# A change to a kernel

A Trainium2 kernel in raw Bass. Each change is traced through the code before it is run; then its result is given, and at the end why.

## The inputs

From the reference program:

~~~python
D_MODEL = 1024
BATCH = 1
SEQ = 256
DEPTH = 2
DEC_BATCH = 8
DEC_SEQ = 1
PAST_LEN = 256
PAGE_SIZE = 128
F32 = jnp.float32
EPS = 1e-6
POOL_WIDTH = D_MODEL // 4
POOL_GROUPS = 4
POOL_GROUP_WIDTH = POOL_WIDTH // POOL_GROUPS
POOL_WINDOWS = (2, 4, 8, 16)
POOL_PREV = max(POOL_WINDOWS) - 1
DIFF_HEADS = 4
DIFF_HEAD_DIM = D_MODEL // 16
DIFF_V_DIM = 2 * DIFF_HEAD_DIM
QK_WIDTH = DIFF_HEADS * 2 * DIFF_HEAD_DIM
ATTN_WIDTH = DIFF_HEADS * DIFF_V_DIM
Q_BLOCK = 128
SSM_WIDTH = D_MODEL // 4
SSM_GROUP_CH = 16
SSM_GROUPS = SSM_WIDTH // SSM_GROUP_CH
SSM_STATE = 64
DT_MIN = 0.001
DT_MAX = 0.1
IN_WIDTH = POOL_WIDTH + 2 * QK_WIDTH + ATTN_WIDTH + SSM_WIDTH
MIX_WIDTH = POOL_WIDTH + ATTN_WIDTH + SSM_WIDTH
NUM_BUCKETS = 32
MAX_EXACT = NUM_BUCKETS // 2
MAX_DISTANCE = 128
N_EXPERTS = 64
TOP_K = 8
N_EXPERT_GROUPS = 8
TOPK_GROUPS = 4
D_EXPERT = D_MODEL // 4
D_SHARED = D_EXPERT
ROUTED_SCALE = 2.5
kernel_name = 'hybrid_pool_diffattn_s5_moe_step'
~~~

The reference program's inputs, by name, type and shape:

~~~text
x_prompt: float32 [1, 256, 1024]
x_sample: float32 [8, 1, 1024]
cache_k: float32 [21, 2, 128, 4, 128]
cache_v: float32 [21, 2, 128, 4, 128]
state_pool: float32 [8, 2, 15, 256]
state_ssm_re: float32 [8, 2, 16, 64]
state_ssm_im: float32 [8, 2, 16, 64]
page_table: int32 [8, 2]
c_prompt: float32 [1, 1024]
c_sample: float32 [8, 1024]
rel_bias: float32 [32, 4]
w_ada: float32 [2, 1024, 6144]
b_ada: float32 [2, 6144]
norm1_g: float32 [2, 1024]
norm2_g: float32 [2, 1024]
final_g: float32 [1024]
w_in: float32 [2, 1024, 2048]
w_out: float32 [2, 1024, 1024]
pool_w: float32 [2, 4, 64, 64]
pool_scale: float32 [2, 256]
lam_q1: float32 [2, 64]
lam_k1: float32 [2, 64]
lam_q2: float32 [2, 64]
lam_k2: float32 [2, 64]
subln_g: float32 [2, 128]
ssm_a_re: float32 [2, 16, 64]
ssm_a_im: float32 [2, 16, 64]
ssm_log_dt: float32 [2, 16]
ssm_b_re: float32 [2, 16, 64, 16]
ssm_b_im: float32 [2, 16, 64, 16]
ssm_c_re: float32 [2, 16, 16, 64]
ssm_c_im: float32 [2, 16, 16, 64]
ssm_d: float32 [2, 256]
glu_w: float32 [2, 256, 256]
glu_b: float32 [2, 256]
router_w: float32 [2, 1024, 64]
router_bias: float32 [2, 64]
exp_w_gate: float32 [2, 64, 1024, 256]
exp_w_up: float32 [2, 64, 1024, 256]
exp_w_down: float32 [2, 64, 256, 1024]
shared_w_gate: float32 [2, 1024, 256]
shared_w_up: float32 [2, 1024, 256]
shared_w_down: float32 [2, 256, 1024]
~~~

## The kernel

This version passes the check below. Parts that the changes do not touch are left out, as marked.

~~~python
import math
import numpy as np
import concourse.bass as bass
from concourse import mybir
F32 = mybir.dt.float32
I32 = mybir.dt.int32
U32 = mybir.dt.uint32
ACT = mybir.ActivationFunctionType
ALU = mybir.AluOpType
AX = mybir.AxisListType
P = 128
D = 1024
KD = D // P
DEPTH = 2
# ... lines 15 to 17 left out
NC = 1 + NS
EPS = 1e-6
POOL_W, HEADS, HD, VD = 256, 4, 64, 128
# ... lines 21 to 25 left out
ORDER = [C_U, C_U + 1, *range(C_U)]
SG, SN, SCH = 16, 64, 16
# ... lines 28 to 31 left out
NE, TOPK, NG, TOPG = 64, 8, 8, 4
PG = NE // NG
assert TOPK == 8 and PG == 8
SCALE_R = 2.5
SEG = 2048
# ... lines 37 to 53 stand in the diff
assert NE // 2 == SPARE == 32
# ... lines 55 to 57 left out
assert sorted(STEPS) == list(range(BLOCKS))
NSTEP = len(STEPS)
NRAW, NDOWN, NX, NY = 5, 4, 8, 4
# ... lines 61 to 67 stand in the diff
PARAMS_STEP, PREP_STEP = 16, 40
TOP = 16384
PAD = 4096
assert BLOCKS * B < TOP and T * TOPK < PAD
# ... lines 72 to 93 left out
K_FIRST = K_BEFORE + P
# ... lines 95 to 137 left out
class Signal:
    def __init__(self, sem, per_layer, first=0):
        self.sem, self.per_layer, self.first = sem, per_layer, first
    def by(self, layer, k):
        return layer * self.per_layer + self.first + k
# ... lines 143 to 146 left out
        self.eng, self.sem, self.made = eng, sem, 0
# ... lines 148 to 155 left out
def program(nc, a, out):
# ... lines 157 to 166 left out
    def sem(name):
        return keep(nc.semaphore(name))
    def sig(name, per_layer):
        return Signal(sem(name), per_layer)
# ... lines 171 to 176 left out
    narrow = sb("narrow", [P, 2, SEG])
# ... lines 178 to 182 left out
    rowsP = sb("rowsP", [P, 4, 512])
# ... lines 184 to 194 left out
    modT = sb("modT", [P, 48, NC])
# ... lines 196 to 220 left out
    ps = keep(nc.psum_tensor("ps", [P, 8, 512], F32))
# ... lines 222 to 245 left out
    modrow_late = placed("modrow_late", "cosT", 0, [P, 4, 512], F32)
# ... lines 247 to 288 left out
    raw = [placed(f"raw{n}", of, first, [P, 2, SEG], F32) for n, (of, first) in enumerate(raw_at)]
    raw[2] = wide[:, 0]
# ... lines 291 to 338 left out
    narrow_loaded = [sem("narrow_loaded0"), sem("narrow_loaded1")]
# ... lines 340 to 347 left out
    cb_copied = sig("cb_copied", 2)
# ... lines 349 to 360 stand in the diff
    sd_ready = sig("sd_ready", 2)
# ... lines 362 to 426 left out
    gu_made = sig("gu_made", NSTEP)
# ... lines 428 to 455 left out
        return x_gathered[n % NX].sem, x_gathered[n % NX].by(layer, 16 * (n // NX + 1))
# ... lines 457 to 472 stand in the diff
        eng.dma_start(late_par[:, :], a["late_par"][layer]).then_inc(params_late.sem, 16)
    @block.sync
    def _(sp):
# ... lines 476 to 479 left out
        def half_block(t):
            return t.rearrange("p (k n) -> p k n", k=KD // 2)
        def block_columns(w, s, j):
            return w[:, 512 * s:512 * s + 512].rearrange("(k p) n -> p k n", p=P)[:, 4 * j:4 * j + 4]
# ... lines 484 to 495 stand in the diff
            for j in range(2):
                if f == 0:
                    sp.dma_start(seg(wide[:, 0, j]), columns(win, ORDER[2 * j] // 2)).then_inc(wide_loaded[0], 16)
                elif f < WIDE_IN:
                    first = ORDER[4 * f] * P
                    assert ORDER[4 * f:4 * f + 4] == list(range(ORDER[4 * f], ORDER[4 * f] + 4))
                    src = win[:, first:first + 512].rearrange("(k p) n -> p k n", p=P)[:, 4 * j:4 * j + 4]
                    sp.dma_start(half_block(wide[:, f % 2, j]), src).then_inc(wide_loaded[f % 2], 16)
# ... lines 504 to 547 stand in the diff
            wait_wide(layer, WIDE_SHARED)
            for j, name in enumerate(("shared_w_gate", "shared_w_up")):
# ... lines 550 to 556 left out
            def gate_up(p, freed, value):
                e = expert_of(p)
                sp.wait_ge(freed.sem, freed.by(layer, value))
                sp.dma_start(raw[p % NRAW][:, :, :].rearrange("p j m -> p (j m)"), gate_up_rows[e])\
# ... lines 561 to 566 left out
            def gate_up_again(o, value):
                p = 2 * o + 1
                e, far = NE * layer + paired(o, 2, NE - 1), paired(o, 3, 1)
                sp.wait_ge(gu_made.sem, gu_made.by(layer, value))
                sp.dma_start(raw[p % NRAW][:, :, :].rearrange("p j m -> p (j m)"), gate_up_rows[e], cond=far)\
                    .then_inc(spare_raw.sem, 16)
            def down_again(o, value):
                p = 2 * o + 1
                e, far = NE * layer + paired(o, 2, NE - 1), paired(o, 3, 1)
                sp.wait_ge(down_made.sem, down_made.by(layer, value))
# ... lines 577 to 583 stand in the diff
            sp.dma_start(narrow[:, 1].rearrange("p (k n) -> p k n", k=2),
                         a["shared_w_down"][layer].rearrange("(k p) n -> p k n", p=P)).then_inc(narrow_loaded[1], 16)
# ... lines 586 to 596 left out
            def parts(g):
                scattered(PARTS_AFTER[g])
                if g == 0:
                    sp.wait_ge(gu_made.sem, gu_made.by(layer, STEP_OF_RAW[1] + 1))
                elif g == 1:
                    sp.wait_ge(down_made.sem, down_made.by(layer, STEP_OF_DOWN[1] + 1))
                elif g == 2:
# ... lines 604 to 636 stand in the diff
                    elif PLACE[n - 1] + NDOWN < NE:
# ... lines 638 to 655 left out
    @block.gpsimd
    def _(pool):
# ... lines 658 to 680 left out
        for layer in range(DEPTH):
# ... lines 682 to 684 left out
            def load_v(b):
# ... lines 686 to 692 stand in the diff
            gp.memset(ue[:, :, 0:PREV], 0.0)
            chain(gp.tensor_copy(ue[:, :, PREV:], projT[:, C_POOL:C_POOL + 2, 0:NP_]))
            inv = cst[:, K_INV:K_INV + 2 * NP_].rearrange("p (c t) -> p c t", c=2)
            source = ue
            L = PREV + NP_
            for n, w in enumerate(WINDOWS):
                dest = (win_a, win_b)[n % 2]
                lo, s = w - 1, w // 2
                chain(gp.tensor_tensor(dest[:, :, lo:L], source[:, :, lo:L], source[:, :, lo - s:L - s], ALU.add))
                rows_, c = slice(64 * (n % 2), 64 * (n % 2) + 64), n // 2
                chain(gp.tensor_tensor(pooled[rows_, c, 0:NP_], dest[rows_, c, PREV:], inv[rows_, c, :], ALU.mult))
                source = dest
# ... lines 705 to 779 left out
    @block.tensor
    def _(pe):
# ... lines 782 to 788 left out
        for k in range(KD):
            ins = turn(ps[:, 4, NC * k:NC * k + NC], xrows[0:NC, 3, P * k:P * k + P], NC)
# ... lines 791 to 799 left out
        def warm(bank, n):
            for _ in range(n):
                mm(ps[:, bank, 0:NP_], ones, cst[:, 0:NP_], start=True, stop=True, skip_group_check=True)
        def sum_square(bank, parts, layer, k, done):
            pe.wait_ge(parts.sem, parts.by(layer, k + 1))
            ins = mm(ps[:, bank, 0:T], ones, hT[:, k, :], start=k == 0, stop=k == KD - 1, skip_group_check=True)
            if k == KD - 1:
                ins.then_inc(done, 1)
        def sum_squares(bank, parts, layer, done):
# ... lines 809 to 820 stand in the diff
                pe.wait_ge(*wide_at(layer, f))
                w = wide[:, f % 2]
            seg = w.rearrange("p j (k n) -> p (j k) n", k=KD // 2)
            for n in range(KD // 4):
# ... lines 825 to 849 stand in the diff
        def turn_mid(layer, bank):
            pe.wait_ge(params_early.sem, params_early.by(layer, 16))
            pe.wait_ge(rows_copied.sem, rows_copied.by(layer, 1))
            turn(ps[:, bank, 0:P], hrow[:, :], P).then_inc(rows_turned.sem, 1)
# ... lines 854 to 862 left out
        ada(0, 0, 0)
# ... lines 864 to 873 left out
        ada(0, 1, 1)
        ada_turn(0, 0, 2, 0)
        turn_mid(0, 7)
        ada_rest(0)
        for layer in range(DEPTH):
            def W(s, k=1):
                pe.wait_ge(s.sem, s.by(layer, k))
            warm(5, 7 if layer > 0 else 4)
            def drive(p):
                if p >= 1:
                    W(bu_used, p)
                for j in range(2):
                    c = 2 * p + j
                    rows_ = slice(32 * (c % 4), 32 * (c % 4) + 32)
# ... lines 888 to 919 left out
            def turn_rows(c0, t, bank):
                for h in range(HEADS):
                    ins = turn(ps[:, bank, P * h:P * h + P], projT[:, c0 + h, P * t:P * t + P], P)
                ins.then_inc(rows_made.sem, 1)
            def turn_samples(c0, n, bank):
                for k in range(n):
                    ins = turn(ps[0:NS, bank, P * k:P * k + P], projT[:, c0 + k, NP_:T], P)
                ins.then_inc(rows_made.sem, 1)
            for i, c in enumerate(ORDER):
# ... lines 929 to 933 left out
                if f == 0:
                    w, first = wide[:, 0, i // 2 % 2].rearrange("p (k n) -> p k n", k=KD), P * (i % 2)
                else:
                    w, first = wide[:, f % 2, :, :].rearrange("p j (k n) -> p (j k) n", k=KD // 2), P * (i % 4)
                for k in range(KD):
                    if i == 0:
                        W(h_ready, 1 + k)
# ... lines 941 to 953 stand in the diff
# ... lines 954 to 979 left out
                elif i == 12:
                    drive(3)
                    W(pool_mixed, 2)
# ... lines 983 to 989 stand in the diff
# ... lines 990 to 1009 left out
            for b in range(NS):
# ... lines 1011 to 1023 left out
                elif b == 2:
                    W(rows_out, 9)
                    ada(layer, ADA_ATTN, 0)
                elif b == 3:
                    ada(layer, ADA_ATTN + 1, 1)
                elif b == 4:
                    W(glu_gate)
                    ada_turn(layer, ADA_ATTN, 4, 256)
                elif b == 5:
                    ada(layer, ADA_ATTN + 2, 5)
# ... lines 1034 to 1038 left out
            def scores(n):
# ... lines 1040 to 1043 left out
                for m in range(2):
                    rows_ = slice(HD * m, HD * m + HD)
                    ins = mm(ps[:, 2 - 2 * i + m, 0:keys], projT[rows_, C_Q + h, P * i:P * i + P],
                             projT[rows_, C_K + h, 0:keys], start=True, stop=True, skip_group_check=True)
# ... lines 1048 to 1056 stand in the diff
            for g in range(PAGES):
# ... lines 1058 to 1071 left out
            def out_part(c, ks):
                s = c // 2
                w = (wide[:, WIDE_OUT % 2, 0] if s == 0 else narrow[:, (s - 1) % 2]).rearrange("p (k n) -> p k n", k=KD)
# ... lines 1075 to 1082 left out
            def prompt_values(h):
# ... lines 1084 to 1086 left out
                mm(ps[:, 4, 0:NP_], rowsP[:, 2, P * h:P * h + P], sbuf_wT[:, h % 2, 0, :],
                   start=True, stop=False)
                mm(ps[:, 4, P:NP_], rowsP[:, 3, P * h:P * h + P], sbuf_wT[:, h % 2, 1, P:NP_],
                   start=False, stop=True).then_inc(pv_made.sem, 1)
            for n in range(2 * HEADS):
# ... lines 1092 to 1100 left out
                    ins = turn(ps[:, 6, P * t:P * t + P], sbuf_w[:, n % 2, P * t:P * t + P], P)
# ... lines 1102 to 1126 stand in the diff
                    out_part(1, out_order[2:4])
# ... lines 1128 to 1137 left out
            for h in range(HEADS):
                ins = mm(ps[32 * h:32 * h + 32, 4, 0:T], ones[:, 0:32], osq[:, h, :], start=True, stop=True,
# ... lines 1140 to 1146 stand in the diff
            for h in range(HEADS):
                mm(ps[:, SPREAD_BANK[h], 0:T], ones[32 * h:32 * h + 1, :], oroot[32 * h:32 * h + 1, :], start=True, stop=True,
                   skip_group_check=True, tile_position=(32 * h, 0)).then_inc(o_spread.sem, 1)
            for c in range(4):
# ... lines 1151 to 1157 stand in the diff
            warm(7, 6)
# ... lines 1159 to 1195 left out
            for t in range(3):
                n = P if t < 2 else NS
                W(picks_ready, t + 1)
                for k in range(TOPK):
                    for h in range(2):
                        ins = mm(ps[64 * h:64 * h + 64, 6, 256:256 + BLOCKS], pick_a[t][0:n, k, :], pick_b[0:n, t, k, :],
# ... lines 1202 to 1208 stand in the diff
                if c >= 3:
# ... lines 1210 to 1213 left out
            def gate_up(n):
                W(x_turned, n + 1)
                pe.wait_ge(*raw_at_step(layer, n))
                w = raw[PLACE[n] % NRAW][:, :, :].rearrange("p j m -> p (j m)").rearrange("p (k s c) -> p k s c", k=KD, s=2)
# ... lines 1218 to 1221 left out
                ins.then_inc(gu_made.sem, 1)
# ... lines 1223 to 1241 left out
            for n in range(NSTEP):
# ... lines 1243 to 1246 left out
                if n == PREP_STEP and layer + 1 < DEPTH:
                    turn_first(layer + 1)
                if n == PREP_STEP + 3 and layer + 1 < DEPTH:
                    turn_mid(layer + 1, 7)
# ... lines 1251 to 1259 stand in the diff
                W(y_summed, t + 1)
# ... lines 1261 to 1289 left out
    @block.scalar
    def _(se):
        act_ = nc.scalar.activation
        chain = Links(se, alink)
        se.wait_ge(cond_loaded, 16 * 3)
        act_(xrows[0:NC, 3, :], xrows[0:NC, 3, :], ACT.Silu).then_inc(start_silu, 1)
        early_parameters(se, 0)
        quarter, epsilon = sm[:, 0:1], sm[:, 1:2]
        def square(parts, done, layer):
            for k in range(KD):
# ... lines 1300 to 1311 stand in the diff
                rows_ = slice(SN * h, SN * h + SN)
                ins = act_(sp_[rows_, 0, :], dtall[rows_, :].rearrange("p (k g) -> p g k", g=2)[:, h, :], ACT.Exp)
            ins.then_inc(dt_ready.sem, 1)
        def prepare_more(layer):
            se.wait_ge(mag_in.sem, mag_in.by(layer, 1))
            act_(sp_[:, 2, :], sp_[:, 1, :], ACT.Exp).then_inc(mag_ready.sem, 1)
        def prepare_lam(layer):
            se.wait_ge(lam_sums.sem, lam_sums.by(layer, 1))
            act_(sm[:, 4:6], sm[:, 2:4], ACT.Exp).then_inc(lam_exp.sem, 1)
        def prepare_sin(layer):
            se.wait_ge(angle_ready.sem, angle_ready.by(layer, 1))
# ... lines 1323 to 1325 left out
        def root(bank):
            act_(rstd[:, :], ps[:, bank, 0:T], ACT.Sqrt, bias=epsilon, scale=1.0 / D).then_inc(sd_ready.sem, 1)
        def shift(layer, first, c0):
            for k in range(KD):
                se.wait_ge(h_scaled.sem, h_scaled.by(layer, first + k + 1))
                act_(hT[:, k, 0:NP_], hT[:, k, 0:NP_], ACT.Identity, bias=modT[:, c0 + k, 0:1]).then_inc(h_ready.sem, 1)
        def sines(layer, p):
            se.wait_ge(angle_ready.sem, angle_ready.by(layer, 2 + p))
# ... lines 1334 to 1339 left out
        ada_copy(0, 0, 0)
        for h in range(HEADS):
            se.wait_ge(start_ready, KD + h + 2)
            act_(skews[:, h, 0:PAST + 1], ps[:, 4 + h, 0:PAST + 1], ACT.Copy).then_inc(start_copied_a, 1)
        prepare_more(0)
        prepare_sin(0)
        ada_copy(0, 1, 1)
        se.wait_ge(sumsq.sem, sumsq.by(0, 1))
        root(3)
        for q in range(2, ADA_FIRST):
            ada_copy(0, q, q % 2)
        sines(0, 0)
# ... lines 1352 to 1361 stand in the diff
            shift(layer, 0, 0)
            rows_to = [(rowsP[:, 0, :], ps[:, 7, :]), (rowsP[:, 1, :], ps[:, 7, :]), (rowsS[:, 0:512], ps[0:NS, 0, :]),
                       (rowsP[:, 2, :], ps[:, 7, :]), (rowsP[:, 3, :], ps[:, 1, :]), (rowsS[:, 512:1024], ps[0:NS, 0, :]),
                       (rowsS[:, 1024:1536], ps[0:NS, 7, :]), (rowsS[:, 1536:1792], ps[0:NS, 1, 0:256]),
                       (poolrow[:, :], ps[0:PREV, 0, 0:256])]
            def copy_rows(n):
                W(rows_made, n + 1)
                act_(rows_to[n][0], rows_to[n][1], ACT.Copy).then_inc(rows_out.sem, 1)
# ... lines 1370 to 1380 stand in the diff
                    sines(layer, 1)
                if i == 1:
                    W(b_turned)
                    act_(bbT[:, :, :, :].rearrange("p a b c -> p (a b c)"), ps[:, 7, :], ACT.Copy).then_inc(cb_copied.sem, 1)
# ... lines 1385 to 1388 left out
                elif i in (9, 10):
                    n = i - 9
                    W(pool_made, n + 1)
                    act_(mixT[:, n, :], ps[:, 7, 0:T], ACT.Copy, scale=pT[:, R_PS + n:R_PS + n + 1]).then_inc(pool_mixed.sem, 1)
                elif i == 12:
                    sines(layer, 3)
                    se.wait_ge(cache_stored, layer + 1)
# ... lines 1396 to 1401 left out
            act_(strow[0:2 * SC, 0, :], ps[0:2 * SC, 6, 0:P], ACT.Copy)
            act_(strow[:, 1, :], ps[:, 6, P:2 * P], ACT.Copy).then_inc(st_copied.sem, 1)
# ... lines 1404 to 1407 left out
                ins = act_(gv[:, c, :], ps[:, 4 + c, 0:T], ACT.Sigmoid, bias=pT[:, R_GB + c:R_GB + c + 1])
# ... lines 1409 to 1421 stand in the diff
                for m in range(2):
# ... lines 1423 to 1426 left out
            def turned(n):
# ... lines 1428 to 1431 left out
                act_(sbuf_wT[:, h % 2, 0:i + 1, P * i:P * i + P],
                     ps[:, 6, 0:P * (i + 1)].rearrange("p (t q) -> p t q", t=i + 1), ACT.Copy)\
# ... lines 1434 to 1436 left out
            def copy_values(h):
                W(pv_made, h + 1)
                act_(oT[:, h, 0:NP_], ps[:, 4, 0:NP_], ACT.Copy).then_inc(pv_copied.sem, 1)
# ... lines 1440 to 1444 left out
            for n in range(2 * HEADS):
# ... lines 1446 to 1453 left out
                if n == 1:
                    ada_copy(layer, WIDE_ADA - 2, 7)
# ... lines 1456 to 1464 stand in the diff
            square_values(HEADS - 1)
# ... lines 1466 to 1479 left out
            for t in range(3):
                n = P if t < 2 else NS
                for g in range(2):
                    W(htok_made, 2 * t + g + 1)
                    act_(htok[0:n, t, :].rearrange("p (h e k j) -> p e h j k", h=2, e=2, k=KD)[:, g],
                         ps[0:n, (4, 7)[g], :].rearrange("p (h j k) -> p h j k", h=2, k=KD), ACT.Copy).then_inc(htok_copied.sem, 1)
            W(sh_made, 1)
            act_(act_sh[:, :, :], ps[:, 0:2, 0:T], ACT.Silu).then_inc(sh_silu.sem, 1)
            se.wait_ge(cache_stored, layer + 2)
            for c in range(KD):
                W(sh_down, c + 1)
                bank = (4, 5, 7)[c % 3]
                act_(shared_p[:, c, :], ps[:, bank, 0:NP_], ACT.Copy, scale=modT[:, 40 + c, 0:1])
                act_(shared_s[:, c, :], ps[:, bank, NP_:T], ACT.Copy).then_inc(sh_copied.sem, 1)
            for n in range(NSTEP):
                W(gu_made, n + 1)
                act_(silu[:, n % 2, :], ps[:, 2 + n % 2, 0:128], ACT.Silu).then_inc(silu_ready.sem, 1)
                if layer + 1 < DEPTH and n == PREP_STEP + 2:
                    prepare_exp(layer + 1)
                elif layer + 1 < DEPTH and n == PREP_STEP + 4:
                    prepare_more(layer + 1)
# ... lines 1501 to 1510 stand in the diff
        root(0)
        yrows = projT[:, :, :].rearrange("p a b -> p (a b)")[:, 0:3 * D].rearrange("p (a b) -> p a b", a=3)
        for t in range(3):
            n = P if t < 2 else NS
            se.wait_ge(last["turned"], t + 1)
            for g in range(2):
                act_(yrows[0:n, t, 512 * g:512 * g + 512], ps[0:n, 1 + 2 * t + g, :], ACT.Copy).then_inc(last["copied"], 1)
    @block.vector
    def _(dve):
        v = nc.vector
        ts, tt, stt, cp = v.tensor_scalar, v.tensor_tensor, v.scalar_tensor_tensor, v.tensor_copy
# ... lines 1522 to 1527 left out
        def norm_scale(A, B, done):
# ... lines 1529 to 1534 left out
            chain(tt(hs_, hs_, A[:, :, 1:NC], ALU.mult))
            tt(hs_, hs_, B[:, :, 1:NC], ALU.add)
            for k in range(KD):
                stt(hT[:, k, 0:NP_], xT[:, k, 0:NP_], A[:, k, 0:1], rstd[:, 0:NP_], ALU.mult, ALU.mult).then_inc(done, 1)
        S = lambda n: sp_[:, n, :]
        def scale_of_norm(n, c, r):
            chain(ts(scA[:, n], modT[:, c:c + 8, :], 1.0, None, ALU.add))
            chain(tt(scA[:, n], scA[:, n], pT[:, r:r + 8].unsqueeze(2).to_broadcast([P, KD, NC]), ALU.mult))
# ... lines 1543 to 1612 left out
        def prepare_lam(layer):
            dve.wait_ge(lam_exp.sem, lam_exp.by(layer, 1))
            chain(tt(sm[:, 6:7], sm[:, 5:6], sm[:, 4:5], ALU.subtract))
# ... lines 1616 to 1623 stand in the diff
        tcol = cst[:, K_T:K_T + NP_]
# ... lines 1625 to 1643 left out
        cp(condT[:, :, 0:NC], ps[:, 4, 0:KD * NC].rearrange("p (a b) -> p a b", a=KD)).then_inc(start_vector, 1)
# ... lines 1645 to 1665 left out
        for layer in range(DEPTH):
            def W(s, k=1):
                dve.wait_ge(s.sem, s.by(layer, k))
            if layer > 0:
                norm_root(layer, 1)
            norm_scale(scA[:, 0], modT[:, 0:8, :], h_scaled.sem)
# ... lines 1672 to 1720 left out
            def pool_samples():
# ... lines 1722 to 1725 left out
                for n, w in enumerate(WINDOWS):
                    rows_, c = slice(64 * (n % 2), 64 * (n % 2) + 64), n // 2
                    ins = v.tensor_reduce(pooled[rows_, c, NP_:T], ueS[rows_, c, :, PREV + 1 - w:], AX.X, ALU.add)
                chain(ins)
                for n, w in enumerate(WINDOWS):
                    rows_, c = slice(64 * (n % 2), 64 * (n % 2) + 64), n // 2
# ... lines 1732 to 1812 left out
            for n in range(2 * HEADS):
# ... lines 1814 to 1816 left out
                if n == 6:
                    W(dec_o_turned)
# ... lines 1819 to 1825 stand in the diff
            scale_of_norm(1, 32, R_N2)
# ... lines 1827 to 1834 left out
            for c in range(KD):
                W(out_made, c + 1)
                g = modT[:, 16 + c, :]
                tt(sm[:, 32 + 8 * (c % 2):40 + 8 * (c % 2)], ps[:, OUT_BANK[c % 4], NP_:T], g[:, 1:NC], ALU.mult)
# ... lines 1839 to 1842 left out
            norm_scale(scA[:, 1], modT[:, 24:32, :], h_scaled.sem)
# ... lines 1844 to 1850 left out
                cp(ytok[n % NY][:, :], ps[:, 5 + n % 2, :]).then_inc(y_copied.sem, 1)
# ... lines 1852 to 1858 stand in the diff
            W(scores_turned)
# ... lines 1860 to 1912 left out
            first = pairs_of(cst[:, K_FIRST:K_FIRST + NE])
# ... lines 1914 to 2020 left out
            for n in range(NSTEP):
# ... lines 2022 to 2029 left out
                if n == 0:
                    W(sh_copied, KD)
                    tt(xT[:, :, 0:NP_], xT[:, :, 0:NP_], shared_p, ALU.add).then_inc(sh_added.sem, 1)
                    chain(tt(shared_s, shared_s, modT[:, 40:48, 1:NC], ALU.mult))
# ... lines 2034 to 2041 left out
                if layer + 1 < DEPTH and n == PREP_STEP + 1:
                    prepare_first(layer + 1)
                elif layer + 1 < DEPTH and n == PREP_STEP + 3:
                    prepare_angle(layer + 1)
                elif layer + 1 < DEPTH and n == PREP_STEP + 5:
                    prepare_mid(layer + 1)
                elif layer + 1 < DEPTH and n == PREP_STEP + 7:
                    prepare_bc(layer + 1)
                elif layer + 1 < DEPTH and n == PREP_STEP + 8:
# ... lines 2051 to 2066 stand in the diff
                    tt(xT[:, :, NP_:T], xT[:, :, NP_:T], tmp, ALU.add).then_inc(sam_added.sem, 1)
            for c in range(KD):
                W(moe_turned, c + 1)
                stt(xT[:, c, 0:NP_], ps[:, c, 0:NP_], modT[:, 40 + c, 0:1], xT[:, c, 0:NP_], ALU.mult, ALU.add).then_inc(x_part.sem, 1)
# ... lines 2071 to 2085 left out
def in_moving_order(gate, up):
    both = np.stack([np.asarray(w).reshape(DEPTH, NE, P, KD, P, 2) for w in (gate, up)])
    return both.transpose(1, 2, 3, 4, 6, 0, 5).reshape(DEPTH, NE, P, 2 * SEG)
def first_blocks(w):
    cut = np.asarray(w)[:, :, 0:512 * ADA_FIRST].reshape(DEPTH, KD, P, ADA_FIRST, 512)
    return cut.transpose(0, 3, 2, 1, 4).reshape(DEPTH, ADA_FIRST, P, KD * 512)
# ... lines 2092 to 2120 left out
    arrays, ins = {}, {}
# ... lines 2122 to 2128 left out
        ins[name] = nc.dram_tensor(f"in_{name}", x.shape, mybir.dt.from_np(x.dtype), kind="ExternalInput").ap()
# ... lines 2130 to 2133 left out
~~~

## The check

Each version is built for the chip and then run in the instruction-level simulator with its race detector on. The run must end, and the outputs must be finite and agree with the reference within bounds. A version can fail by a data race, a semaphore race, a deadlock, NaN or inf, wrong values, a read of memory that it has not written, or a refusal by the build. The simulator fills memory that was never written with NaN and refuses most reads of bytes that still belong to an earlier tile.

## Change 1, to the kernel above

~~~diff
--- before.py
+++ after.py
@@ -37,17 +37,25 @@
 ADA_SEGS, IN_SEGS, OUT_SEGS = 6 * D // 256, IN_W // 256, D // 256
 WIDE_ADA, WIDE_IN = ADA_SEGS // 2, IN_SEGS // 2
 ADA_FIRST = 4
-ADA_IN = {ADA_FIRST: 5, ADA_FIRST + 1: 8, ADA_FIRST + 2: 11}
-ADA_ATTN = ADA_FIRST + len(ADA_IN)
+ADA_IN = [{0: (1, 0), 2: (0, 4), 4: (1, 1), 6: (0, 5), 8: (1, 2), 10: (0, 6), 12: (1, 3)},
+          {5: (1, 4), 8: (1, 5), 11: (1, 6)}]
+ADA_ATTN = ADA_FIRST + 3
 ADA_RING = ADA_ATTN + 1
-ADA_LOAD = {ADA_FIRST: 1, ADA_FIRST + 1: 2, ADA_FIRST + 2: 3, ADA_FIRST + 3: 4}
+ADA_ORDER = [(0, q) for q in range(ADA_FIRST)]
+for layer_, blocks_ in enumerate(ADA_IN):
+    ADA_ORDER += list(blocks_.values()) + [(layer_, q) for q in range(ADA_ATTN, WIDE_ADA)]
+ADA_AT = {block: n + 1 for n, block in enumerate(ADA_ORDER)}
+assert sorted(ADA_ORDER) == [(layer_, q) for layer_ in range(DEPTH) for q in range(WIDE_ADA)]
+NARROW_AT = [{block: n for n, block in enumerate([*ADA_IN[layer_].values(), (layer_, ADA_ATTN)])} for layer_ in range(DEPTH)]
+NARROW_LOAD = [{0: [(1, 0)], 1: [(0, 4), (1, 1)], 2: [(0, 5), (1, 2)], 3: [(0, 6), (1, 3)], 4: [(0, ADA_ATTN)]},
+               {1: [(1, 4)], 2: [(1, 5)], 3: [(1, 6)], 4: [(1, ADA_ATTN)]}]
 WIDE_OUT = WIDE_IN + WIDE_ADA - ADA_RING
 WIDE_SHARED = WIDE_OUT + 1
 WIDE_FILLS = WIDE_SHARED + 1
-NARROW_OUT = 2 * (ADA_RING - ADA_FIRST)
-NARROW_SHARED = NARROW_OUT + OUT_SEGS - 1
-NARROW_FILLS = NARROW_SHARED + 1
-assert WIDE_FILLS % 2 == 0 and NARROW_FILLS % 2 == 0
+NARROW_OUT = [2 * len(blocks_) for blocks_ in NARROW_AT]
+NARROW_SHARED = [n + OUT_SEGS - 1 for n in NARROW_OUT]
+NARROW_FIRST = [0, NARROW_SHARED[0] + 1]
+assert WIDE_FILLS % 2 == 0 and NARROW_FIRST[1] % 2 == 0
 B = 64
 SPARE = T * TOPK // (B + 1)
 BLOCKS = NE + SPARE
@@ -61,7 +69,7 @@
 STEP_OF_RAW = [max(n for n in range(NSTEP) if PLACE[n] % NRAW == r) for r in range(NRAW)]
 STEP_OF_DOWN = [max(n for n in range(NSTEP) if PLACE[n] % NDOWN == r) for r in range(NDOWN)]
 assert STEP_OF_RAW == [90, 92, 93, 95, 89] and STEP_OF_DOWN == [90, 92, 93, 95]
-EARLY_RAW = [[1, 2, 3, 4], [4, 0, 2, 3]]
+EARLY_RAW = [1, 2, 3, 4]
 assert NRAW < 2 * FIXED_PAIRS
 PARTS_AFTER = [min(NSTEP - TOPK + 2 * g + 1, NSTEP - 2) for g in range(TOPK // 2)]
 OUT_BANK, SPREAD_BANK = [5, 7, 0, 1], [2, 3, 4, 6]
@@ -349,12 +357,9 @@
     dt_ready, mag_ready, lam_exp = sig("params_scalar", 3).parts()
     angle_ready = sig("angle_ready", 1 + SC // 2)
     sines_ready = sig("sines_ready", 1 + SC // 2)
-    ada_loaded = [sig(f"ada_loaded{q}", 16) for q in range(ADA_FIRST)]
+    ada_loaded = [sem(f"ada_loaded{q}") for q in range(ADA_FIRST)]
     x_part = sig("x_part", KD)
-    ada_made = sig("ada_made", 12)
-    ada_copied = sig("ada_copied", 12)
-    ada_turned = sig("ada_turned", 12)
-    ada_late = sig("ada_late", WIDE_ADA - ADA_FIRST)
+    ada_made, ada_copied, ada_turned, ada_late = sem("ada_made"), sem("ada_copied"), sem("ada_turned"), sem("ada_late")
     mod_ready = sig("mod_ready", 3)
     squares_1, squares_2 = sig("squares_1", KD), sig("squares_2", KD)
     sumsq = sig("sumsq", 2)
@@ -457,16 +462,19 @@
     def scattered_at(layer, n):
         return y_scattered[n % NY].sem, y_scattered[n % NY].by(layer, 16 * (n // NY + 1))
     block = keep(nc.Block())
-    def early_at(layer, q):
-        return narrow if (layer, q) == (0, 2) else raw[EARLY_RAW[layer][q]]
-    def modrow_at(q):
-        if q < ADA_FIRST:
+    def early_at(q):
+        return narrow if q == 2 else raw[EARLY_RAW[q]]
+    def modrow_at(layer, q):
+        if (layer, q) in ADA_ORDER[:ADA_FIRST]:
             return modrow[:, q % 2, :]
-        return rowsP[:, 2 + q % 2, :] if q in ADA_IN else modrow_late[:, q % 4, :]
+        for blocks in ADA_IN:
+            if (layer, q) in blocks.values():
+                return rowsP[:, 2 + list(blocks.values()).index((layer, q)) % 2, :]
+        return modrow_late[:, q % 4, :]
     def wide_at(layer, f):
         return wide_loaded[f % 2], 32 * (layer * (WIDE_FILLS // 2) + f // 2 + 1)
     def narrow_at(layer, f):
-        return narrow_loaded[f % 2], 16 * (layer * (NARROW_FILLS // 2) + f // 2 + 1)
+        return narrow_loaded[f % 2], 16 * ((NARROW_FIRST[layer] + f) // 2 + 1)
     def early_parameters(eng, layer):
         eng.dma_start(early_par[:, :], a["early_par"][layer]).then_inc(params_early.sem, 16)
     def late_parameters(eng, layer):
@@ -484,12 +492,14 @@
         def load(sem_, dst, src):
             sp.dma_start(dst, src, allow_slow_non_contiguous=True).then_inc(sem_, 16)
         def wait_wide(layer, f):
-            if f < 2:
-                sp.wait_ge(ada_made.sem, ada_made.by(layer, ((2, 4), (3, 3))[layer][f]))
+            if f < 2 and layer == 0:
+                sp.wait_ge(ada_made, ADA_AT[0, (1, 3)[f]])
+            elif f < 2:
+                sp.wait_ge(gu_made.sem, gu_made.by(layer - 1, STEP_OF_RAW[(2, 4)[f]] + 1))
             elif f < WIDE_IN + 2:
                 sp.wait_ge(proj_made.sem, proj_made.by(layer, 4 * (f - 1)))
             else:
-                sp.wait_ge(ada_made.sem, ada_made.by(layer, f - 2 - WIDE_IN + ADA_RING + 1))
+                sp.wait_ge(ada_made, ADA_AT[layer, f - 2 - WIDE_IN + ADA_RING])
         def wide_fill(layer, f):
             ada, win = a["w_ada"][layer], a["w_in"][layer]
             wait_wide(layer, f)
@@ -504,44 +514,48 @@
                 else:
                     sp.dma_start(half_block(wide[:, f % 2, j]), block_columns(ada, f - WIDE_IN + ADA_RING, j))\
                         .then_inc(wide_loaded[f % 2], 16)
-        def early_ada(layer, q):
-            sp.dma_start(early_at(layer, q)[:, :, :].rearrange("p j n -> p (j n)"), a["ada_first"][layer, q]).then_inc(ada_loaded[q].sem, 16)
-        def narrow_ada(layer, q):
-            if q > ADA_FIRST:
-                sp.wait_ge(ada_made.sem, ada_made.by(layer, q))
+        def early_ada(q):
+            sp.dma_start(early_at(q)[:, :, :].rearrange("p j n -> p (j n)"), a["ada_first"][0, q]).then_inc(ada_loaded[q], 16)
+        def narrow_ada(layer, block):
+            of, q = block
+            n = NARROW_AT[layer][block]
+            if n > 0:
+                sp.wait_ge(ada_made, ADA_AT[block] - 1)
             elif layer == 0:
-                sp.wait_ge(ada_made.sem, ada_made.by(layer, 3))
+                sp.wait_ge(ada_made, ADA_AT[0, 2])
             else:
                 sp.wait_ge(x_ready.sem, x_ready.by(layer, 1))
             for j in range(2):
-                sp.dma_start(half_block(narrow[:, j]), block_columns(a["w_ada"][layer], q, j)).then_inc(narrow_loaded[j], 16)
+                if q < ADA_FIRST:
+                    sp.dma_start(narrow[:, j], a["ada_first"][of, q][:, SEG * j:SEG * j + SEG]).then_inc(narrow_loaded[j], 16)
+                else:
+                    sp.dma_start(half_block(narrow[:, j]), block_columns(a["w_ada"][of], q, j)).then_inc(narrow_loaded[j], 16)
         load(cond_loaded, xrows[0:1, 3, :], a["c_prompt"])
         load(cond_loaded, xrows[1:NC, 3, :], a["c_sample"])
         load(cond_loaded, cst[:, :], a["consts"])
         for t in range(2):
             load(x_loaded, xrows[:, t, :], a["x_prompt"][0, P * t:P * t + P, :])
         load(x_loaded, xrows[0:NS, 2, :], a["x_sample"][:, 0, :])
-        early_ada(0, 0)
+        early_ada(0)
         load(rel_loaded, relb[:, :], a["rel_bias"])
         load(rel_loaded, poolrow[0:KD, 0:P], a["final_g"].rearrange("(k p) -> k p", p=P))
         for q in range(1, ADA_FIRST):
-            early_ada(0, q)
+            early_ada(q)
         for layer in range(DEPTH):
             wout = a["w_out"][layer]
             for f in range(WIDE_OUT):
                 wide_fill(layer, f)
                 if (layer, f) == (0, 0):
                     late_parameters(sp, 0)
-                for q in range(ADA_FIRST, ADA_RING):
-                    if ADA_LOAD[q] == f:
-                        narrow_ada(layer, q)
+                for block in NARROW_LOAD[layer].get(f, []):
+                    narrow_ada(layer, block)
             wait_wide(layer, WIDE_OUT)
             for j in range(2):
                 sp.dma_start(seg(wide[:, WIDE_OUT % 2, 0])[:, 4 * j:4 * j + 4],
                              columns(wout, 0)[:, 4 * j:4 * j + 4]).then_inc(wide_loaded[WIDE_OUT % 2], 16)
             for f in range(OUT_SEGS - 1):
                 if f < 2:
-                    sp.wait_ge(ada_made.sem, ada_made.by(layer, ADA_RING))
+                    sp.wait_ge(ada_made, ADA_AT[layer, ADA_ATTN])
                 else:
                     sp.wait_ge(out_made.sem, out_made.by(layer, 2 * f))
                 sp.dma_start(seg(narrow[:, f % 2]), columns(wout, f + 1)).then_inc(narrow_loaded[f % 2], 16)
@@ -577,7 +591,7 @@
                 sp.dma_start(dn[p % NDOWN][:, :, :].rearrange("p j n -> p (j n)"), down_rows[e], cond=far)\
                     .then_inc(spare_down.sem, 16)
             gate_up(0, attn_mixed, HEADS)
-            sp.wait_ge(ada_late.sem, ada_late.by(layer, WIDE_ADA - ADA_FIRST))
+            sp.wait_ge(ada_late, ADA_AT[layer, WIDE_ADA - 1] - ADA_FIRST)
             gate_up(1, ssm_mixed, 1)
             gate_up(2, out_first_used, 1)
             sp.wait_ge(out_made.sem, out_made.by(layer, 2 * (OUT_SEGS - 1)))
@@ -604,33 +618,19 @@
                     sp.wait_ge(down_made.sem, down_made.by(layer, STEP_OF_DOWN[3] + 1))
                 else:
                     sp.wait_ge(gu_made.sem, gu_made.by(layer, STEP_OF_RAW[0] + 1))
-                    if layer + 1 < DEPTH:
-                        sp.wait_ge(ada_made.sem, ada_made.by(layer + 1, 2))
                 count = 2 if g < 3 else 1
                 for t in range(2):
                     sp.dma_start(ypart[t][g][:, 0:count, :],
                                  ytok_k[P * t:P * t + P, 2 * g:2 * g + count, :]).then_inc(y_loaded[g][t].sem, 16)
-            def next_ada(q):
-                if layer + 1 < DEPTH:
-                    sp.wait_ge(gu_made.sem, gu_made.by(layer, STEP_OF_RAW[EARLY_RAW[layer + 1][q]] + 1))
-                    early_ada(layer + 1, q)
             for n in range(NSTEP):
                 if n % 3 == 1:
                     gate_up_again(n // 3, n + 1)
                 elif PLACE[n] + NRAW < NE:
                     gate_up(PLACE[n] + NRAW, gu_made, n + 1)
-                if n == STEP_OF_RAW[4]:
-                    next_ada(0)
-                elif n == STEP_OF_RAW[0]:
-                    next_ada(1)
-                elif n == STEP_OF_RAW[1]:
+                if n == STEP_OF_RAW[1]:
                     parts(0)
-                elif n == STEP_OF_RAW[2]:
-                    next_ada(2)
                 elif n == NSTEP - 2:
                     parts(1)
-                elif n == STEP_OF_RAW[3]:
-                    next_ada(3)
                 if n >= 1:
                     if n % 3 == 2:
                         down_again(n // 3, n)
@@ -686,7 +686,8 @@
                 for g in range(PAGES):
                     load(v_loaded[b % 4].sem, vpages[b][:, g, :], vcf[pages[b * PAGES + g] * DEPTH + layer])
             pool.wait_ge(x_ready.sem, x_ready.by(layer, 1))
-            pool.wait_ge(ada_made.sem, ada_made.by(layer, ADA_FIRST))
+            if layer == 0:
+                pool.wait_ge(ada_made, ADA_AT[0, 0])
             for b in range(2):
                 load_k(b)
             pool.wait_ge(proj_copied.sem, proj_copied.by(layer, 4))
@@ -809,12 +810,13 @@
             for k in range(KD):
                 sum_square(bank, parts, layer, k, done)
         def ada(layer, q, bank):
-            if q < ADA_FIRST:
-                pe.wait_ge(ada_loaded[q].sem, ada_loaded[q].by(layer, 16))
-                w = early_at(layer, q)
+            if (layer, q) in ADA_ORDER[:ADA_FIRST]:
+                pe.wait_ge(ada_loaded[q], 16)
+                w = early_at(q)
             elif q < ADA_RING:
+                at = 0 if (layer, q) in NARROW_AT[0] else 1
                 for j in range(2):
-                    pe.wait_ge(*narrow_at(layer, 2 * (q - ADA_FIRST) + j))
+                    pe.wait_ge(*narrow_at(at, 2 * NARROW_AT[at][layer, q] + j))
                 w = narrow
             else:
                 f = q - ADA_RING + WIDE_IN
@@ -825,25 +827,20 @@
                 for g in range(4):
                     ins = mm(ps[32 * g:32 * g + 32, bank, :], condT[:, 2 * g + n, :], seg[:, 2 * g + n],
                              start=n == 0, stop=n == KD // 4 - 1, skip_group_check=True, tile_position=(0, 32 * g))
-            ins.then_inc(ada_made.sem, 1)
+            ins.then_inc(ada_made, 1)
         def ada_turn(layer, q, bank, first):
-            pe.wait_ge(ada_copied.sem, ada_copied.by(layer, q + 1))
-            rows_ = modrow_at(q)
+            pe.wait_ge(ada_copied, ADA_AT[layer, q])
+            rows_ = modrow_at(layer, q)
             for j in range(4):
                 ins = mm(ps[:, bank, first + NC * j:first + NC * j + NC], rows_[:, P * j:P * j + P], cst[:, K_SUM:K_SUM + NC],
                          start=True, stop=True)
-            ins.then_inc(ada_turned.sem, 1)
+            ins.then_inc(ada_turned, 1)
         def ada_rest(layer):
             for q in range(2, ADA_FIRST):
-                pe.wait_ge(ada_copied.sem, ada_copied.by(layer, q - 1))
+                pe.wait_ge(ada_copied, ADA_AT[layer, q - 2])
                 ada(layer, q, q % 2)
                 ada_turn(layer, q - 1, 2, 4 * NC * (q - 1))
             ada_turn(layer, ADA_FIRST - 1, 2, 4 * NC * (ADA_FIRST - 1))
-        def ada_early(layer):
-            ada(layer, 0, 0)
-            ada(layer, 1, 1)
-            ada_turn(layer, 0, 2, 0)
-            ada_rest(layer)
         def turn_first(layer):
             pe.wait_ge(params_early.sem, params_early.by(layer, 16))
             turn(ps[:, 7, 0:R_ALL], prow[:, :], R_ALL).then_inc(rows_turned.sem, 1)
@@ -941,13 +938,13 @@
                     ins = mm(ps[:, i % 2, 0:T], w[:, k, first:first + P], hT[:, k, :],
                              start=k == 0, stop=k == KD - 1)
                 ins.then_inc(proj_made.sem, 1)
-                for q in ADA_IN:
-                    if i == ADA_IN[q]:
-                        if q > ADA_FIRST:
-                            W(ada_late, q - ADA_FIRST)
-                        ada(layer, q, 5)
-                    elif i == ADA_IN[q] + 1:
-                        ada_turn(layer, q, 5, 0)
+                if i - 1 in ADA_IN[layer]:
+                    ada_turn(*ADA_IN[layer][i - 1], 5, 0)
+                if i in ADA_IN[layer]:
+                    block = ADA_IN[layer][i]
+                    if NARROW_AT[layer][block] > 0:
+                        pe.wait_ge(ada_late, ADA_AT[block] - 1 - ADA_FIRST)
+                    ada(*block, 5)
                 if i == 1:
                     W(crow_ready)
                     for r in range(2):
@@ -983,7 +980,7 @@
                     W(proj_copied, 12)
                     turn_rows(C_K, 0, 7)
                 elif i == 13:
-                    W(ada_late, len(ADA_IN))
+                    pe.wait_ge(ada_late, ADA_AT[layer, ADA_ATTN] - 1 - ADA_FIRST)
                     read_out(2)
                     W(rows_out, 1)
                     turn_rows(C_K, 1, 7)
@@ -1048,9 +1045,9 @@
                 ins.then_inc(scored.sem, 1)
             W(dec_products, NS)
             scores(0)
-            W(ada_copied, ADA_ATTN + 2)
+            pe.wait_ge(ada_copied, ADA_AT[layer, ADA_ATTN + 1])
             scores(1)
-            W(ada_late, len(ADA_IN) + 1)
+            pe.wait_ge(ada_late, ADA_AT[layer, ADA_ATTN] - ADA_FIRST)
             ada_turn(layer, ADA_ATTN + 1, 4, 256)
             ada_turn(layer, ADA_ATTN + 2, 5, 0)
             W(comb_ready)
@@ -1102,25 +1099,25 @@
                 ins.then_inc(w_turned.sem, 1)
                 if n == 0:
                     W(w32_ready)
-                    W(ada_late, len(ADA_IN) + 3)
+                    pe.wait_ge(ada_late, ADA_AT[layer, ADA_ATTN + 2] - ADA_FIRST)
                     for b in range(4):
                         decode_values(b)
                 elif n == 1:
                     ada(layer, WIDE_ADA - 2, 7)
                 elif n == 2:
-                    W(ada_copied, WIDE_ADA - 1)
+                    pe.wait_ge(ada_copied, ADA_AT[layer, WIDE_ADA - 2])
                     ada(layer, WIDE_ADA - 1, 7)
                 elif n == 3:
                     for b in range(4, NS):
                         decode_values(b)
                 elif n == 4:
-                    W(ada_copied, WIDE_ADA)
+                    pe.wait_ge(ada_copied, ADA_AT[layer, WIDE_ADA - 1])
                     ada_turn(layer, WIDE_ADA - 2, 7, 0)
                     ada_turn(layer, WIDE_ADA - 1, 7, 64)
                 elif n == 6:
                     W(pool_mixed, 2)
                     W(ssm_mixed)
-                    W(ada_late, WIDE_ADA - ADA_FIRST)
+                    pe.wait_ge(ada_late, ADA_AT[layer, WIDE_ADA - 1] - ADA_FIRST)
                     pe.wait_ge(*wide_at(layer, WIDE_OUT))
                     out_part(1, out_order[:2])
                 elif n == 7:
@@ -1140,7 +1137,7 @@
                          skip_group_check=True, tile_position=(0, 32 * h))
             ins.then_inc(o_sums.sem, 1)
             W(biased_ready, 2 * HEADS)
-            pe.wait_ge(*narrow_at(layer, NARROW_OUT))
+            pe.wait_ge(*narrow_at(layer, NARROW_OUT[layer]))
             for c in range(2, 4):
                 out_part(c, out_order[:4])
             W(o_root)
@@ -1151,7 +1148,7 @@
                 out_part(c, out_order[4:]).then_inc(out_made.sem, 1)
             for c in range(4, KD):
                 if c % 2 == 0:
-                    pe.wait_ge(*narrow_at(layer, NARROW_OUT + c // 2 - 1))
+                    pe.wait_ge(*narrow_at(layer, NARROW_OUT[layer] + c // 2 - 1))
                 W(out_added, c - 3)
                 out_part(c, out_order).then_inc(out_made.sem, 1)
             sum_squares(4, squares_2, layer, sumsq.sem)
@@ -1202,7 +1199,7 @@
                                  start=t + k == 0, stop=(t, k) == (2, TOPK - 1), skip_group_check=True, tile_position=(0, 64 * h))
                 ins.then_inc(table_made.sem, 1)
             W(sh_act)
-            pe.wait_ge(*narrow_at(layer, NARROW_SHARED))
+            pe.wait_ge(*narrow_at(layer, NARROW_SHARED[layer]))
             w = narrow[:, 1].rearrange("p (k n) -> p k n", k=2)
             W(htok_copied, 6)
             for c in range(KD):
@@ -1251,9 +1248,6 @@
                 if n == PREP_STEP + 6 and layer + 1 < DEPTH:
                     turn_late(layer + 1)
             down(NSTEP - 1)
-            if layer + 1 < DEPTH:
-                ada_early(layer + 1)
-                pe.wait_ge(mod_ready.sem, mod_ready.by(layer + 1, 1))
             W(y_loaded[3][0], 16)
             warm(7, 6)
             for t in range(2):
@@ -1300,12 +1294,15 @@
                 se.wait_ge(parts.sem, parts.by(layer, k + 1))
                 act_(hT[:, k, :], xT[:, k, :], ACT.Square).then_inc(done.sem, 1)
         def ada_copy(layer, q, bank):
-            se.wait_ge(ada_made.sem, ada_made.by(layer, q + 1))
-            if q >= ADA_ATTN:
-                se.wait_ge(ada_turned.sem, ada_turned.by(layer, q - 3))
-            elif q >= 2:
-                se.wait_ge(ada_turned.sem, ada_turned.by(layer, q - 1))
-            act_(modrow_at(q), ps[:, bank, :], ACT.Copy).then_inc(ada_copied.sem, 1)
+            n = ADA_AT[layer, q]
+            se.wait_ge(ada_made, n)
+            if ADA_ATTN <= q < ADA_ATTN + 3:
+                se.wait_ge(ada_turned, n - 1 - (q - ADA_ATTN))
+            elif q >= ADA_ATTN:
+                se.wait_ge(ada_turned, ADA_AT[layer, ADA_ATTN + 2])
+            elif n > 2:
+                se.wait_ge(ada_turned, n - 2)
+            act_(modrow_at(layer, q), ps[:, bank, :], ACT.Copy).then_inc(ada_copied, 1)
         def prepare_exp(layer):
             se.wait_ge(rows_copied.sem, rows_copied.by(layer, 1))
             for h in range(2):
@@ -1352,10 +1349,10 @@
         for layer in range(DEPTH):
             def W(s, k=1):
                 se.wait_ge(s.sem, s.by(layer, k))
-            def ada_columns(q, bank, first):
-                W(ada_turned, q + 1)
+            def ada_columns(of, q, bank, first):
+                se.wait_ge(ada_turned, ADA_AT[of, q])
                 act_(modT[:, 4 * q:4 * q + 4, :], ps[:, bank, first:first + 4 * NC].rearrange("p (a b) -> p a b", b=NC),
-                     ACT.Copy).then_inc(ada_late.sem, 1)
+                     ACT.Copy).then_inc(ada_late, 1)
             if layer > 0:
                 W(sumsq, 1)
                 root(0)
@@ -1370,11 +1367,10 @@
             for i, c in enumerate(ORDER):
                 W(proj_made, i + 1)
                 act_(projT[:, c, :], ps[:, i % 2, 0:T], ACT.Copy).then_inc(proj_copied.sem, 1)
-                for q in ADA_IN:
-                    if i == ADA_IN[q]:
-                        ada_copy(layer, q, 5)
-                    elif i == ADA_IN[q] + 1:
-                        ada_columns(q, 5, 0)
+                if i - 1 in ADA_IN[layer]:
+                    ada_columns(*ADA_IN[layer][i - 1], 5, 0)
+                if i in ADA_IN[layer]:
+                    ada_copy(*ADA_IN[layer][i], 5)
                 if layer > 0 and i == 0:
                     sines(layer, 0)
                 if i == 2:
@@ -1409,13 +1405,13 @@
             ins.then_inc(glu_gate.sem, 1)
             ada_copy(layer, ADA_ATTN, 0)
             ada_copy(layer, ADA_ATTN + 1, 1)
-            ada_columns(ADA_ATTN, 4, 256)
+            ada_columns(layer, ADA_ATTN, 4, 256)
             ada_copy(layer, ADA_ATTN + 2, 5)
             W(dec_max)
             act_(pe64[:, :], pe64[:, :], ACT.Exp, bias=sm[0:ROWS, 9:10], accum_out=sm[0:ROWS, 10:11])\
                 .then_inc(dec_exp.sem, 1)
-            ada_columns(ADA_ATTN + 1, 4, 256)
-            ada_columns(ADA_ATTN + 2, 5, 0)
+            ada_columns(layer, ADA_ATTN + 1, 4, 256)
+            ada_columns(layer, ADA_ATTN + 2, 5, 0)
             def exps(n):
                 keys = P * (n % 2 + 1)
                 W(negmax, n + 1)
@@ -1456,9 +1452,9 @@
                 elif n == 2:
                     ada_copy(layer, WIDE_ADA - 1, 7)
                 elif n == 4:
-                    W(ada_turned, WIDE_ADA)
-                    ada_columns(WIDE_ADA - 2, 7, 0)
-                    ada_columns(WIDE_ADA - 1, 7, 64)
+                    se.wait_ge(ada_turned, ADA_AT[layer, WIDE_ADA - 1])
+                    ada_columns(layer, WIDE_ADA - 2, 7, 0)
+                    ada_columns(layer, WIDE_ADA - 1, 7, 64)
                     W(dec_pv, NS)
                     act_(od, ps[:, 5, :], ACT.Copy).then_inc(dec_o_copied.sem, 1)
             copy_values(HEADS - 1)
@@ -1501,10 +1497,7 @@
                     prepare_sin(layer + 1)
                 elif layer + 1 < DEPTH and n == PREP_STEP + 9:
                     prepare_lam(layer + 1)
-            if layer + 1 < DEPTH:
-                for q in range(ADA_FIRST):
-                    ada_copy(layer + 1, q, q % 2)
-            else:
+            if layer + 1 == DEPTH:
                 act_(sm[:, 20:21], epsilon, ACT.Sqrt)
             square(x_part, squares_1, layer + 1)
         se.wait_ge(sumsq.sem, sumsq.by(DEPTH, 1))
@@ -1616,8 +1609,13 @@
             tt(sm[:, 6:7], sm[:, 6:7], cst[:, bass.ds(K_LAM + 2 * layer, 1)], ALU.subtract)
             chain(tt(sm[:, 7:8], pT[:, R_SUB:R_SUB + 1], cst[:, bass.ds(K_LAM + 1 + 2 * layer, 1)], ALU.mult))
         def modulate(layer):
-            dve.wait_ge(ada_turned.sem, ada_turned.by(layer, ADA_FIRST))
-            tt(modT[:, 0:16, :], ps[:, 2, 0:16 * NC].rearrange("p (a b) -> p a b", b=NC),
+            if layer == 0:
+                dve.wait_ge(ada_turned, ADA_FIRST)
+                source = ps[:, 2, 0:16 * NC].rearrange("p (a b) -> p a b", b=NC)
+            else:
+                dve.wait_ge(ada_late, ADA_AT[layer - 1, WIDE_ADA - 1] - ADA_FIRST)
+                source = modT[:, 0:16, :]
+            tt(modT[:, 0:16, :], source,
                pT[:, R_BADA:R_BADA + 16].unsqueeze(2).to_broadcast([P, 16, NC]), ALU.add).then_inc(mod_ready.sem, 1)
             dve.wait_ge(mod_ready.sem, mod_ready.by(layer, 1))
             scale_of_norm(0, 8, R_N1)
@@ -1819,7 +1817,7 @@
                     for h in range(HEADS):
                         ins = cp(oT[:, h, NP_:T], ps[:, 5, 32 * h:32 * h + 32].rearrange("p (b h) -> p h b", h=HEADS)[:, h, :])
                     ins.then_inc(o_ready.sem, 1)
-            W(ada_late, 2 + HEADS)
+            dve.wait_ge(ada_late, ADA_AT[layer, ADA_ATTN + 2] - ADA_FIRST)
             tt(modT[:, 16:40, :], modT[:, 16:40, :],
                pT[:, R_BADA + 16:R_BADA + 40].unsqueeze(2).to_broadcast([P, 24, NC]), ALU.add).then_inc(mod_ready.sem, 1)
             W(mod_ready, 2)
@@ -1852,7 +1850,7 @@
             def copy_actT(n):
                 W(act_turned, n + 1)
                 cp(actT[:, n % 2, :], ps[:, 4, 0:P]).then_inc(actT_ready.sem, 1)
-            W(ada_late, WIDE_ADA - ADA_FIRST)
+            dve.wait_ge(ada_late, ADA_AT[layer, WIDE_ADA - 1] - ADA_FIRST)
             tt(modT[:, 40:48, :], modT[:, 40:48, :],
                pT[:, R_BADA + 40:R_BADA + 48].unsqueeze(2).to_broadcast([P, 8, NC]), ALU.add).then_inc(mod_ready.sem, 1)
             W(mod_ready, 3)
@@ -2051,16 +2049,15 @@
                     prepare_late(layer + 1)
                 elif layer + 1 < DEPTH and n == PREP_STEP + 10:
                     prepare_lam(layer + 1)
+                elif layer + 1 < DEPTH and n == PREP_STEP + 12:
+                    modulate(layer + 1)
             copy_y(NSTEP - 1)
             W(sgate_moved, 32)
             ts(gsel[:, :], cst[0:NS * TOPK, K_AB:K_AB + NS], gflat[:, :], None, ALU.mult).then_inc(gsel_ready.sem, 1)
             for g in range(1, TOPK // 2):
                 for t in range(2):
                     sum_parts(t, g)
-                if g == 2:
-                    if layer + 1 < DEPTH:
-                        modulate(layer + 1)
-                elif g == 3:
+                if g == 3:
                     W(sam_made)
                     tmp = rstd[:, 0:KD * NS].rearrange("p (c b) -> p c b", c=KD)
                     chain(tt(tmp, ps[:, KD - 1, NP_:NP_ + KD * NS].rearrange("p (c b) -> p c b", c=KD), modT[:, 40:48, 1:NC], ALU.mult))
~~~

### Trace

Step 1. Hunks in order.
- Constants: `ADA_IN` becomes one table per layer; `ADA_ORDER`, `ADA_AT`, `NARROW_AT`, `NARROW_LOAD`, `NARROW_FIRST` are new.
- `EARLY_RAW` is flattened. The `ada_*` signals become plain semaphores.
- `early_at`, `modrow_at` and `narrow_at` are rewritten.
- SP: `wait_wide`, `narrow_ada` and the load loop change; `next_ada` and one wait in `parts(3)` go.
- Pool: the `ada_made` wait is now layer 0 only, value 1.
- PE: sources and waits in `ada`; bank 5 is used at every even i of layer 0; `ada_early` and the tail `mod_ready` wait go.
- ACT: `ada_copy`, `ada_columns`; the tail copies go.
- DVE: `modulate(1)` reads modT at step 52.

Step 2. Numbers. WIDE_ADA = 12, WIDE_IN = 4, ADA_ATTN = 7, ADA_RING = 8. ADA_AT: (0,0..3) = 1..4; (1,0) 5, (0,4) 6, (1,1) 7, (0,5) 8, (1,2) 9, (0,6) 10, (1,3) 11; (0,7..11) = 12..16; (1,4..11) = 17..24. That is 24 distinct blocks, so the assertion holds. PE issues `ada` in this order: prologue, i = 0, 2, ..., 12, then 7 to 11; layer 1 at i = 5, 8, 11. Turns and column copies follow the same order, so one running count serves each semaphore.

Step 3. Narrow counts. Layer 0 has 8 blocks: NARROW_OUT 16, NARROW_SHARED 19, NARROW_FIRST[1] 20. Semaphore 0 receives 8 + out fills 16 and 18 = 10 loads; semaphore 1 receives 8 + fill 17 + fill 19 = 10. Layer 1 f = 0 asks for 16*(20//2+1) = 176, the eleventh load. Correct. Source halves: `[:, SEG * j:SEG * j + SEG]` of a 4096-wide row gives [P, 2048], matching `narrow[:, j]` and the k-major view that PE takes.

Step 4. Could SP block PE in layer 0? Fill 0 waits 2 and (1,0) waits 3, both from the prologue. Fill 1 waits 4; (0,4) waits 5, from i = 0; (1,1) waits 6, from i = 2. Fill 2 waits proj 4; (0,5) waits 7, from i = 4, whose columns use fill 1, already issued. (1,2) waits 8, from i = 6. Fill 3 waits proj 8; (0,6) waits 9, from i = 8, on fill 2; (1,3) waits 10, from i = 10. Fill 4 waits proj 12; (0,7) waits 11, from i = 12, on fill 3. Each request depends only on earlier issues, so SP closes no cycle.

Step 5. Bank 5. At i = 2 PE needs `ada_late` 6-1-4 = 1, given by ACT's `ada_columns` at i = 1, which precedes that iteration's other ACT branch. At i = 12 it needs 10, less an arithmetic slip: (1,3) has ADA_AT 11, so the value is 11-1-4 = 6, from ACT i = 11. At i = 13 the wait is 12-1-4 = 7, the columns of (1,3), whose turn stands earlier in the same PE iteration. So `read_out(2)` follows the last ACT read of the bank. Its banks are left out, as are those of `drive`.

Step 6. Does the wait at i = 13 hang? ACT must finish its i = 12 branch first: `sines(layer, 3)`, `cache_stored` and some omitted lines. PE's turn of K rows at i = 12 is already issued. `angle_ready` comes from omitted DVE lines; nothing printed makes it need `read_out(2)`. No printed cycle, but this is a tighter coupling than before.

Step 7. rowsP slots. (1,0) to slot 2, (0,4) to 3, (1,1) to 2. `ada_copy` of (1,1) waits turned 5, the turn of (1,0), so slot 2 is free. (1,3) uses slot 2 and is turned at i = 13; V goes there by copy_rows(3), after `rows_made` 4. PE matmuls complete in program order, as the Trainium skill states on the tensor engine page, and only the second of those row turns is issued at i = 13 after the ada turn. Slot 2 is safe. Any alias of rowsP live in i = 0..4 of layer 0 is not printed.

Step 8. modrow_late. q = 7, 8, 9 wait turned 11 in layer 0 and 19 in layer 1; q = 10, 11 wait 14 or 22. Slots are 3, 0, 1, 2, 3; the second use of 3 comes after the turn of q = 7. PE issues turns 8 and 9 before `ada` 10, so the wait is reachable.

Step 9. Does writing layer 1's columns spoil layer 0's modT[0:16]? ACT writes 0:4 at i = 1. ACT's own `shift` read 0:8 earlier, and proj 1 needed every `h_ready`. DVE's `tt(hs_, hs_, B[:, :, 1:NC], ALU.add)` precedes the `h_scaled` increments that `shift` waits for. Part 8:16 was consumed by `scale_of_norm(0, ...)` in `modulate(0)`, before scA was used. No printed later reader of 0:16 in layer 0.

Step 10. `modulate(1)` at n = 52 waits `ada_late` 16-4 = 12, which covers (1,0..3). The pT preparations stand at steps 41 to 50, before it. It adds in place, [P,16,NC] over [P,16,NC], and `mod_ready` becomes 4 = by(1,1) after layer 0's three. scA[:, 0] has no printed reader until layer 1 starts, which is after layer 0's use. The MoE steps read 40:48 only.

Step 11. Bias waits. The 16:40 add waits 14-4 = 10: six blocks of layer 0 plus four of layer 1. In layer 1 it is 22-4 = 18. The 40:48 add waits 12 or 20. All agree with the counts.

Step 12. Layer 1 wide fills. f = 0 waits `gu_made` 94, f = 1 waits 90: the last reads of raw[2] (`wide[:, 0]`) and raw[4]. Exact placement of raw[4] is omitted, but layer 0's old and new waits tie q = 3, held in raw[4], to fill 1. The removed `next_ada` wrote the same two buffers at the same two counts. `parts(3)` waits raw[0]'s last step; the dropped wait guarded a block no longer loaded there.

Step 13. Pool. In layer 0 of the early buffers only raw[1] lies outside narrow and wide, and (0,0) reads it: value 1 is its release. In layer 1 `x_ready` remains; its increment is left out, but the residual follows `moe_turned` and `y_summed`, hence the last gate/up reads.

Step 14. PE tail. The removed `mod_ready` wait protected DVE's read of bank 2, which no longer exists. `warm(7, 6)` now follows `y_loaded[3][0]` directly in both layers. Later bank writes wait `y_summed`. In layer 0 ACT's tail goes straight to `square`, gated by `x_part`.

Step 15. Weighing. No printed line yields a fault. The riskiest new access is ACT's early write of modT[0:4] at i = 1, closed against DVE's reads by `se.wait_ge(h_scaled.sem, ...)` in `shift`, and against ACT's own reads by `h_ready` and proj 1. Remaining doubt: hidden users of bank 5 or rowsP in i = 0..4, and the ACT coupling at i = 13. The version is expected to pass.

Verdict before the run: it passes the check (chance of passing: 78 in 100).

### Result

The version passed the check. It also gave the right result on a Trainium2 chip.

## Why change 1 passed

A near version failed with a data race:

~~~text
PsumBankConflict: PSUM bank conflict (core 0): Activation READ(ps) and the earlier PE WRITE(ps) both use PSUM bank 7, partitions 0-31, and nothing orders them: the earlier instruction is PE instruction #528 and engine Activation is only synchronized with PE instructions through #524.
Prior Instruction I-10854 :  PE Matmult out=[dt.float32@ps_set+3675:[[4096, 128], [1, 9]]] in=[dt.float32@cst_set+1614:[[1646, 128], [1, 9]], dt.float32@modrow_late_49_set+1920:[[2048, 128], [1, 128]]] start_tensor_calc=True stop_tensor_calc=True tile_size=(128, 128) tile_position=(0, 0)  update:S[ada_turned]++1
[cut]
~~~

From that version to this one:

~~~diff
--- before.py
+++ after.py
@@ -1453,4 +1453,5 @@
                     ada_copy(layer, WIDE_ADA - 1, 7)
                 elif n == 4:
+                    se.wait_ge(ada_turned, ADA_AT[layer, WIDE_ADA - 1])
                     ada_columns(layer, WIDE_ADA - 2, 7, 0)
                     ada_columns(layer, WIDE_ADA - 1, 7, 64)
~~~

The easiest place to break is bank 7 at `n == 4`. PE issues `ada_turn(layer, WIDE_ADA - 2, 7, 0)` and then `ada_turn(layer, WIDE_ADA - 1, 7, 64)`, four matmuls each, while ACT reads the same bank in two copies. The wait inside `ada_columns` for the first copy covers only its own block: `ADA_AT` 15 in layer 0, 23 in layer 1. The added `se.wait_ge(ada_turned, ADA_AT[layer, WIDE_ADA - 1])` raises that to 16 or 24 before either read, so both turns are complete.

The near version lacks that line. Its message fits exactly: the PE write at ps+3675 is 3584 + 91, and 91 = 64 + 3·9, the fourth matmul of the second turn. Its operand at 1920 = 3·512 + 384 is slot 3, j = 3, which is q = 11. ACT was synchronized through #524, four matmuls before #528, which is the end of the first turn. The columns are disjoint, but the bank and partitions 0-31 are the same.

The deciding rule stands in the message and in the Trainium skill's PSUM page: two engines on one bank and quadrant need an order, whatever the columns. On trn2 such an overlap raises `PSUM_COLLISION`; the near version on the chip is not run. The kernel before the change had the same protection as `W(ada_turned, WIDE_ADA)`.

The trace in hindsight. The forecast was right. The running counts of steps 2, 5, 8 and 11, recounted from `ADA_ORDER`, decided it. Two statements are loose, and neither bears on the verdict. Step 1 says that bank 5 is used at every even i of layer 0, but `ADA_IN[0]` ends at i = 12, so i = 14 has no block, and the turns use bank 5 at the odd i from 1 to 13. Step 5 first gives 10 for the wait at i = 12 and corrects it to 6 in the same sentence. Step 8 checked the `modrow_late` slots for q = 10 and 11 but never the two turns sharing bank 7 or the `ada_turned` wait at `n == 4`, so the riskiest place went untested. Steps 5, 6, 7, 12 and 13 leaned in part on left-out lines: the banks of `read_out` and `drive`, aliases of rowsP, `angle_ready`, the placement of raw, and the increment of `x_ready`. The pass settles, for the simulator's checks, the doubts about bank 5, rowsP and the ACT coupling at i = 13; the chip run gave the right result.

To carry over. When per-layer semaphore waits are renumbered into one running count, check for each PSUM bank and quadrant that receives several matmul groups with no PE wait on the reader between them that the reader's first wait covers the last group written there, not only the group it reads.
